# A change to a kernel

A Trainium2 kernel in raw Bass. Each change is traced through the code before it is run; then its result is given, and at the end why.

## The inputs

From the reference program:

~~~python
D_MODEL = 1024
BATCH = 1
SEQ = 512
DEPTH = 2
GRID_W = 64
CTX_LEN = 256
N_MIXERS = 3
N_MOD = 9
EPS = 1e-6
ROPE_BASE = 10000.0
D_FF = 128 * ((8 * D_MODEL + 3 * 128 - 1) // (3 * 128))
MLA_HEADS = D_MODEL // 128
MLA_NOPE = 128
MLA_ROPE = 64
MLA_V = 128
MLA_Q_RANK = 3 * D_MODEL // 8
MLA_KV_RANK = D_MODEL // 4
Q_BLOCK = 128
RET_HEADS = D_MODEL // 256
RET_DK = 256
RET_DV = 512
RET_CHUNK = 128
S5_GROUP = 16
S5_GROUPS = D_MODEL // S5_GROUP
S5_STATE = 64
S5_CHUNK = 128
DT_MIN = 1e-3
DT_MAX = 1e-1
N_MLA = (DEPTH + N_MIXERS - 1) // N_MIXERS
N_RET = (DEPTH + N_MIXERS - 2) // N_MIXERS
N_S5 = (DEPTH + N_MIXERS - 3) // N_MIXERS
kernel_name = 'hybrid_mla_retention_s5_dit'
~~~

The reference program's inputs, by name, type and shape:

~~~text
x: float32 [1, 512, 1024]
c: float32 [1, 1024]
ctx: float32 [1, 256, 1024]
c_ctx: float32 [1024]
ada_w: float32 [2, 1024, 9216]
ada_b: float32 [2, 9216]
norm_g: float32 [2, 3, 1024]
ffn_w_in: float32 [2, 2, 1024, 5632]
ffn_w_out: float32 [2, 2, 2816, 1024]
mla_w_in: float32 [1, 1024, 704]
mla_q_norm: float32 [1, 384]
mla_kv_norm: float32 [1, 256]
mla_w_uq: float32 [1, 384, 1536]
mla_w_ukv: float32 [1, 256, 2048]
mla_q_gain: float32 [1, 192]
mla_k_gain: float32 [1, 192]
mla_w_o: float32 [1, 1024, 1024]
ret_w_in: float32 [1, 1024, 6144]
ret_log1m_gamma: float32 [1, 2, 4]
ret_gn_gain: float32 [1, 2048]
ret_w_o: float32 [1, 2048, 1024]
s5_lam_re: float32 [0, 2, 64, 64]
s5_lam_im: float32 [0, 2, 64, 64]
s5_log_dt: float32 [0, 2, 64]
s5_b_re: float32 [0, 2, 64, 64, 16]
s5_b_im: float32 [0, 2, 64, 64, 16]
s5_c_re: float32 [0, 2, 64, 16, 64]
s5_c_im: float32 [0, 2, 64, 16, 64]
s5_d: float32 [0, 1024]
s5_glu_w: float32 [0, 1024, 2048]
s5_glu_b: float32 [0, 2048]
~~~

## The kernel

This version passes the check below. Parts that the changes do not touch are left out, as marked.

~~~python
from contextlib import ExitStack, contextmanager
import numpy as np
import concourse.bass as bass
from concourse import mybir
F32 = mybir.dt.float32
F32R = mybir.dt.float32r
ACT = mybir.ActivationFunctionType
ALU = mybir.AluOpType
AX_X = mybir.AxisListType.X
P = 128
D = 1024
KD = D // P
S, L = 512, 256
T = S + L
D_FF = P * ((8 * D + 3 * P - 1) // (3 * P))
BLOCKS = D_FF // (2 * P)
UNIT = 2048
N_MOD = 9
EPS = 1e-6
HEADS, NOPE, ROPE, DV = 8, 128, 64, 128
Q_RANK, KV_RANK = 384, 256
PAIRS = HEADS // 2
# ... lines 23 to 34 left out
Y_SETS = ((6, 7), (0, 2), (3, 5))
STREAMS = ((0, S), (S, L))
_cols = {}
_at = 0
for _name, _n in (("c", KD * 2), ("ada_b", 2 * N_MOD * KD), ("norm_g", 6 * KD * 2), ("q_norm", 3), ("kv_norm", 2),
                  ("qg_nope", 1), ("qg_rope", 1), ("kg_nope", 1), ("kg_rope", 1), ("gn", 16), ("log1m", 8)):
# ... lines 41 to 46 stand in the diff
        self.n, self.i, self.per = {}, None, {}
    def ahead(self, sem, n):
        k = self.n.get(sem.name, 0) + n
        if self.i is None or not self.per.get(sem.name):
            return k
        return self.i * self.per[sem.name] + k
    def next(self, sem, n=1):
        v = self.ahead(sem, n)
        self.n[sem.name] = self.n.get(sem.name, 0) + n
        return v
    @contextmanager
    def loop(self, eng, times, per):
        before = dict(self.n)
        self.per = {s.name: v for s, v in per.items()}
        with eng.Fori(0, times) as i:
            self.i = i
            yield i
        took = {k: v - before.get(k, 0) for k, v in self.n.items() if v != before.get(k, 0)}
        assert took == self.per, f"an iteration takes {took}"
        for k, v in took.items():
            self.n[k] = before.get(k, 0) + v * times
        self.i, self.per = None, {}
def build(nc, weights, ada, vecs, consts, x_in, rope_mla, rope_ret, dist_in, out):
    with ExitStack() as ctx:
        def sb(name, shape, dt=F32, where=ctx):
            return where.enter_context(nc.sbuf_tensor(name, shape, dt))
        def sem(name):
            return ctx.enter_context(nc.semaphore(name))
        ps = ctx.enter_context(nc.psum_tensor("ps", [P, 8, 512], F32))
        h = sb("h", [P, KD, T])
        xnh = sb("xnh", [P, KD, T], F32R)
        xnl = sb("xnl", [P, KD, T], F32R)
# ... lines 79 to 88 stand in the diff
        c_act = sb("c_act", [P, KD, 32])
        lg = sb("lg", [P, 5, 8])
        row = sb("row", [P, 3, 2])
        eps = sb("eps", [P, 1])
        def v(name):
# ... lines 94 to 96 left out
        hidh = sb("hidh", [P, 2, 2, T], F32R, ffn_mem)
# ... lines 98 to 102 left out
        ada_rows = sb("ada_rows", [P, ADA_PER, 256], F32, ffn_mem)
        ffn_mem.close()
        mla_mem = ExitStack()
        cqn = sb("cqn", [P, 2, 3, T], F32R, mla_mem)
        ckvn = sb("ckvn", [P, 2, 2, T], F32R, mla_mem)
        krr = sb("krr", [P, 2, T], F32R, mla_mem)
        qrr = sb("qrr", [P, 2, T], F32R, mla_mem)
        qn = sb("qn", [P, 2, 2, T], F32R, mla_mem)
        kn = sb("kn", [P, 2, 2, T], F32R, mla_mem)
# ... lines 112 to 117 stand in the diff
        rk = sb("rk", [P, 2, 2, T], F32R, ret_mem)
        rv = sb("rv", [P, 2, 6, 256], F32R, ret_mem)
        st = sb("st", [P, 2, 6, S], F32R, ret_mem)
        cr = sb("cr", [P, 2, S], F32, ret_mem)
        dist = sb("dist", [P, DIST_W], F32, ret_mem)
        dec = sb("dec", [P, 4, S], F32, ret_mem)
        rt = sb("rt", [P, 3, S], F32, ret_mem)
        rrs = sb("rrs", [P, S], F32, ret_mem)
# ... lines 126 to 133 left out
        loaded, x_loaded = sem("loaded"), sem("x_loaded")
        raw_full = [sem(f"raw_full{s}") for s in range(2)]
        w_hi = [sem(f"w_hi{s}") for s in range(2)]
        w_ready = [sem(f"w_ready{s}") for s in range(2)]
        ada_full = [sem(f"ada_full{s}") for s in range(2)]
        ada_used, ada_part, ada_row = sem("ada_used"), sem("ada_part"), sem("ada_row")
        ada_psum, ada_evac = sem("ada_psum"), sem("ada_evac")
        tab_full = sem("tab_full")
        dve_step = sem("dve_step")
        setup_done = sem("setup_done")
        sq_done, sq_added, ms_full, std_done = sem("sq_done"), sem("sq_added"), sem("ms_full"), sem("std_done")
        rms_ready, rms_full = sem("rms_ready"), sem("rms_full")
        prod_done, xn_hi, xn_ready = sem("prod_done"), sem("xn_hi"), sem("xn_ready")
        glu_full, silu_done, hid_done = sem("glu_full"), sem("silu_done"), sem("hid_done")
# ... lines 148 to 153 stand in the diff
        s_full, max_done, exp_done, p_done = sem("s_full"), sem("max_done"), sem("exp_done"), sem("p_done")
        pt_full, pt_hi, pt_ready = sem("pt_full"), sem("pt_hi"), sem("pt_ready")
        o_full, o_hi, o_ready = sem("o_full"), sem("o_hi"), sem("o_ready")
        lg_ready, lg_step = sem("lg_ready"), sem("lg_step")
        dec_exp, dec_done = sem("dec_exp"), sem("dec_done")
        qk_full, qk_val, qk_hi, qk_ready = sem("qk_full"), sem("qk_val"), sem("qk_hi"), sem("qk_ready")
        sc_full, sc_val, sc_hi, sc_ready = sem("sc_full"), sem("sc_val"), sem("sc_hi"), sem("sc_ready")
        osum_ready, mu_full, cen_done = sem("osum_ready"), sem("mu_full"), sem("cen_done")
        vsq_done, vsq_added, var_full, rstd_done = sem("vsq_done"), sem("vsq_added"), sem("var_full"), sem("rstd_done")
        g_full, g_silu, g_val, g_hi, g_ready = sem("g_full"), sem("g_silu"), sem("g_val"), sem("g_hi"), sem("g_ready")
        stored = sem("stored")
# ... lines 165 to 171 left out
        def _(sp):
            c = Count()
            sp.dma_start(vec[:], vecs).then_inc(loaded, 16)
            sp.dma_start(mats[:], consts).then_inc(loaded, 16)
# ... lines 176 to 178 left out
            with c.loop(sp, (N_UNITS - 2) // 2, {w_ready[0]: 1, w_ready[1]: 1}) as i:
                for s in range(2):
                    sp.wait_ge(w_ready[s], c.next(w_ready[s]))
                    sp.dma_start(raw[:, s, :], weights[bass.ds(i * 2 + (2 + s), 1)].rearrange("u p e -> (u p) e")
                                 ).then_inc(raw_full[s], 16)
            if N_UNITS % 2:
                sp.wait_ge(w_ready[0], c.next(w_ready[0]))
# ... lines 186 to 192 left out
        def _(pool):
# ... lines 194 to 208 left out
            pool.wait_ge(xn_ready, c.next(xn_ready, KD))
            pool.dma_start(cs[:], rope_mla).then_inc(tab_full, 16)
            pool.wait_ge(xn_ready, c.next(xn_ready, KD))
# ... lines 212 to 214 left out
            pool.wait_ge(xn_ready, c.next(xn_ready, 2 * KD))
# ... lines 216 to 218 left out
        def _(pe):
            c = Count()
            mm = nc.tensor.matmul
            def three(dst, lhs, rhs, first, last, rows=slice(0, P)):
                mm(dst, lhs[1][rows], rhs[0][rows], start=first, stop=False)
                mm(dst, lhs[0][rows], rhs[1][rows], start=False, stop=False)
                return mm(dst, lhs[0][rows], rhs[0][rows], start=False, stop=last)
            def w(s, a, n=P):
                return wh[:, s, a:a + n], wl[:, s, a:a + n]
            def xn(k, a, n):
                return xnh[:, k, a:a + n], xnl[:, k, a:a + n]
# ... lines 230 to 239 left out
            def ada_turn():
                pe.wait_ge(ada_row, c.next(ada_row))
                for u in range(ADA_PER):
                    for j in range(2):
                        at = 256 + 4 * u + 2 * j
                        ins = mm(ps[:, 4, at:at + 2], ada_rows[:, u, j * P:j * P + P], pick, start=True, stop=True)
                ins.then_inc(ada_psum, 1)
# ... lines 247 to 253 stand in the diff
                n, m = n_tok // 4, P // halves
                for i in range(halves):
                    for g in range(4):
                        col = 2 * g + i
                        for bank, t0, t1 in ((banks[0], 0, S), (banks[1], S, T)):
                            a, b = max(t0, g * n), min(t1, g * n + n)
                            if a < b:
                                ins = mm(ps[m * i:m * i + m, bank, a - t0:b - t0],
                                         quarter[:, col:col + 1].to_broadcast([P, m]), inv[:, a - g * n:b - g * n],
                                         start=True, stop=True)
                return ins
            def mean_square():
                pe.wait_ge(sq_added, c.next(sq_added, KD))
                quarter_sums(7, L, ssum, T).then_inc(ms_full, 1)
                pe.wait_ge(rms_ready, c.next(rms_ready))
                spread((6, 7), rms, T).then_inc(rms_full, 1)
            def ffn(n_streams, ada_halves, ada_first, slot, gate_units=0):
                streams = STREAMS[:n_streams]
                def up(j, s, first=False, wait_hid=True, y_left=0, wait_ada=False):
                    pe.wait_ge(w_ready[s], c.next(w_ready[s]))
# ... lines 274 to 279 left out
                    if first:
                        for k in range(KD):
                            pe.wait_ge(xn_ready, c.next(xn_ready))
# ... lines 283 to 293 left out
                def down(par, s, tail=False, ada_at=None):
                    pe.wait_ge(w_ready[s], c.next(w_ready[s]))
                    pe.wait_ge(hid_ready, c.next(hid_ready, 2))
                    for m in range(KD):
                        if m in (1, 2) and not tail:
                            pe.wait_ge(hid_done, c.ahead(hid_done, m))
# ... lines 300 to 305 left out
                        ins.then_inc(y_full, 1)
# ... lines 307 to 311 left out
                up(0, s0, first=True, wait_hid=False)
                up(1, s1, wait_hid=False)
                if ada_halves:
                    pe.wait_ge(hid_done, c.ahead(hid_done, 2))
# ... lines 316 to 346 left out
            pe.wait_ge(setup_done, c.next(setup_done))
            for g in range(0, ADA_FIRST - ADA_GATE, ADA_PER):
                ada_batch(g)
            mean_square()
            slot = ffn(2, 2, ADA_0, 0, ADA_GATE)
# ... lines 352 to 389 stand in the diff
            tiles = [(hh, q) for hh in range(2) for q in (4, 5, 0, 1, 2, 3)]
            def scores(n, hh, q):
                if n >= 2:
                    pe.wait_ge(exp_done, c.next(exp_done))
                b = 2 * (n % 2)
                qs = slice(q * P, q * P + P)
                for t0, n_key in (STREAMS if q < 4 else STREAMS[1:]):
                    bank = ps[:, b + (t0 > 0), 0:n_key]
                    ks = slice(t0, t0 + n_key)
# ... lines 399 to 402 left out
            def turn(n, hh, q):
# ... lines 404 to 406 left out
                for kc in (range(6) if q < 4 else (4, 5)):
                    ins = mm(ps[:, 4 + kc // 4, (kc % 4) * P:(kc % 4) * P + P], nrm[:, n % 2, kc * P:kc * P + P],
                             nrm[:, 2, (n % 2) * P:(n % 2) * P + P], start=True, stop=True)
                ins.then_inc(pt_full, 1)
            def weigh(hh, part):
                keys = (4, 5) if part == 2 else range(6)
                q0, bank, at = ((0, 6, 0), (L, 6, L), (L, 7, 0))[part]
                for kc in keys:
                    ins = three(ps[:, bank, at:at + L], (vv[0][:, kc, hh * DV:hh * DV + DV], vv[1][:, kc, hh * DV:hh * DV + DV]),
                                (pt[0][:, kc, q0:q0 + L], pt[1][:, kc, q0:q0 + L]), kc == keys[0], kc == keys[-1])
# ... lines 417 to 472 stand in the diff
                        weigh(hh, 0)
                    if q == 4 and hh == 1:
                        pe.wait_ge(pt_ready, c.ahead(pt_ready, 1))
                        weigh(0, 1)
# ... lines 477 to 483 left out
                for kk, s in enumerate((s0, s1)):
                    pe.wait_ge(w_ready[s], c.next(w_ready[s]))
                    for n_y in range(KD * kk, KD * kk + KD):
# ... lines 487 to 491 left out
                        ins.then_inc(y_full, 1)
# ... lines 493 to 500 left out
            def values(s, banks, first):
                pe.wait_ge(w_ready[s], c.next(w_ready[s]))
                for tc in range(6):
                    if tc == 4:
                        pe.wait_ge(v_ready, c.next(v_ready))
                    at = 256 * (tc % 2)
# ... lines 507 to 509 left out
                    if tc % 2:
                        ins.then_inc(v_full, 1)
                pe.wait_ge(v_ready, c.next(v_ready, 2))
# ... lines 513 to 519 left out
            with c.loop(pe, RET_HEADS, {w_ready[0]: 4, w_ready[1]: 4, v_ready: 6, qk_ready: 2, sc_ready: 6,
                                        osum_ready: 1, cen_done: 1, vsq_added: 4, rms_ready: 1, g_ready: 4, y_added: 16}):
                pe.wait_ge(w_ready[s0], c.next(w_ready[s0]))
                for k in range(KD):
                    pe.wait_ge(xn_ready, xn_before + k + 1)
# ... lines 525 to 527 left out
                pe.wait_ge(w_ready[s1], c.next(w_ready[s1]))
# ... lines 529 to 546 left out
                pe.wait_ge(w_ready[s0], c.next(w_ready[s0]))
                def gate(j, s, bank):
                    for k in range(KD):
                        ins = three(ps[:, bank, :], w(s, k * 256 + (j % 2) * P), xn(k, 0, S), k == 0, k == KD - 1)
# ... lines 551 to 557 stand in the diff
                pe.wait_ge(w_ready[s1], c.next(w_ready[s1]))
                pe.wait_ge(cen_done, c.next(cen_done))
                gate(2, s1, 4)
                pe.wait_ge(rms_ready, c.next(rms_ready))
                spread((1, None), rrs, S).then_inc(rms_full, 1)
                gate(3, s1, 5)
                for half, s in enumerate((s0, s1)):
                    pe.wait_ge(g_ready, c.next(g_ready, 2))
                    pe.wait_ge(w_ready[s], c.next(w_ready[s]))
                    for n_y in range(KD * half, KD * half + KD):
# ... lines 568 to 572 left out
                        ins.then_inc(y_full, 1)
# ... lines 574 to 578 left out
        def _(act):
            c = Count()
            fn = nc.scalar.activation
            def split_hi(s, n=UNIT):
                act.wait_ge(raw_full[s], c.next(raw_full[s], 16))
                fn(wh[:, s, 0:n], raw[:, s, 0:n], ACT.Copy).then_inc(w_hi[s], 1)
            def ada_copy():
                act.wait_ge(ada_used, c.next(ada_used, ADA_PER))
                fn(ada_rows[:].rearrange("p u e -> p (u e)"), ps[:, 1, :], ACT.Copy).then_inc(ada_row, 1)
            def squares(m, wait_h=True):
# ... lines 589 to 592 left out
                fn(act_buf[:, m % 2, :], h[:, m, :], ACT.Square).then_inc(sq_done, 1)
            def norm(layer, k, n_y=None):
# ... lines 595 to 601 left out
                fn(rms[:], ps[:, 7, L:L + T // 4], ACT.Sqrt, bias=eps[:, 0:1], scale=1.0 / D).then_inc(std_done, 1)
# ... lines 603 to 608 left out
            def ffn(n_streams, slot, ada_halves=0, gate_units=0, last=False):
                n_tok = (S, T)[n_streams - 1]
                def up(j, par, s, wait_buf=True, refill=True):
# ... lines 612 to 619 left out
                    fn(hidh[:, par, j, 0:n_tok], act_buf[:, j, 0:n_tok], ACT.Copy).then_inc(hid_hi, 1)
                    if refill:
                        split_hi(s)
                def down(s, refill=True, ada=False):
                    if ada:
                        ada_copy()
                    act.wait_ge(y_full, c.next(y_full, KD))
# ... lines 627 to 664 left out
            act.wait_ge(dve_step, c.next(dve_step, 2))
            fn(c_act[:, :, 0:2], v("c").rearrange("p (k j) -> p k j", j=2), ACT.Silu).then_inc(setup_done, 1)
            fn(lg[:, 0, :], v("log1m"), ACT.Exp).then_inc(lg_step, 1)
            act.wait_ge(lg_step, c.next(lg_step, 2))
            fn(lg[:, 2, :], lg[:, 1, :], ACT.Ln).then_inc(lg_step, 1)
# ... lines 670 to 672 left out
            split_hi(0)
            split_hi(1)
            act.wait_ge(x_loaded, 16)
            norm(0, 0, 0)
            slot = ffn(2, 0, 2, ADA_GATE)
            ada_copy()
# ... lines 679 to 723 stand in the diff
                act.wait_ge(max_done, c.next(max_done))
                b, e = n % 2, n % 2
                cols = (0, T) if q < 4 else (S, T)
                flat = ps[:, 2 * b:2 * b + 2, :].rearrange("p b t -> p (b t)")
                fn(nrm[:, e, cols[0]:cols[1]], flat[:, cols[0]:cols[1]], ACT.Exp, bias=row[:, 0, b:b + 1],
                   accum_out=row[:, 1, b:b + 1]).then_inc(exp_done, 1)
            def turned(n, hh, q):
                act.wait_ge(pt_full, c.next(pt_full))
                if q < 4:
                    fn(pt[0][:, 0:4, q * P:q * P + P], ps[:, 4, :].rearrange("p (k q) -> p k q", k=4), ACT.Copy)
                q0 = q * P if q < 4 else L + (q - 4) * P
                fn(pt[0][:, 4:6, q0:q0 + P], ps[:, 5, 0:256].rearrange("p (k q) -> p k q", k=2), ACT.Copy
                   ).then_inc(pt_hi, 1)
            def attended(hh, context):
                act.wait_ge(o_full, c.next(o_full))
# ... lines 739 to 770 stand in the diff
                        exponent(n + 1, *tiles[n + 1])
                    if q == 1:
                        attended(hh, 1)
# ... lines 774 to 779 stand in the diff
                    split_hi(s)
            norm(0, 2, 2 * KD * PAIRS)
            slot = ffn(2, slot, 2)
            norm(1, 0)
# ... lines 784 to 787 left out
            def part(wait, done, dst, src):
                act.wait_ge(wait, c.next(wait))
                fn(dst, src, ACT.Copy).then_inc(done, 1)
            with c.loop(act, RET_HEADS, {dec_done: 1, qk_full: 2, qk_val: 4, v_full: 6, sc_val: 6, o_full: 4, cen_done: 1,
# ... lines 792 to 796 left out
                fn(rt_flat[:, 0:640], rt_flat[:, 0:640], ACT.Exp).then_inc(dec_exp, 1)
# ... lines 798 to 804 left out
                fn(rk[:, 0, 1, S:T], ps[:, 5, 0:L], ACT.Copy).then_inc(qk_hi, 1)
# ... lines 806 to 818 left out
                for j in range(4):
                    if j >= 2:
                        act.wait_ge(vsq_added, c.next(vsq_added))
                    fn(rt[:, j % 2, :], dec[:, j, :], ACT.Square).then_inc(vsq_done, 1)
                c.next(vsq_added, 2)
                act.wait_ge(var_full, c.next(var_full))
                fn(rrs[:, 0:P], ps[:, 1, 0:P], ACT.Sqrt, bias=eps[:, 0:1], scale=1.0 / RET_DV).then_inc(rstd_done, 1)
                for j in range(4):
                    act.wait_ge(g_full, c.next(g_full))
                    fn(rt[:, 2, :], ps[:, 2 + j, :], ACT.Silu).then_inc(g_silu, 1)
# ... lines 829 to 831 left out
                for s in (s0, s1):
                    act.wait_ge(y_full, c.next(y_full, KD))
# ... lines 834 to 837 left out
        def _(dve):
            c = Count()
            tt, ts, stt = nc.vector.tensor_tensor, nc.vector.tensor_scalar, nc.vector.scalar_tensor_tensor
            def split_lo(s, n=UNIT):
                dve.wait_ge(w_hi[s], c.next(w_hi[s]))
                tt(wl[:, s, 0:n], raw[:, s, 0:n], wh[:, s, 0:n].bitcast(F32), ALU.subtract).then_inc(w_ready[s], 1)
            def step(ins):
                ins.then_inc(dve_step, 1)
                dve.wait_ge(dve_step, c.next(dve_step))
            def ada_out(chunk, n=ADA_PER):
                dve.wait_ge(ada_psum, c.next(ada_psum))
                b0 = _cols["ada_b"][0]
                at = slice(chunk, chunk + 2 * n) if isinstance(chunk, int) else bass.ds(chunk, 2 * n)
                bias = vec[:, b0:b0 + 2 * N_MOD * KD].rearrange("p (k j) -> p k j", j=1)[:, at, :]
# ... lines 852 to 855 left out
            def coefs(layer, k):
                g0 = _cols["norm_g"][0] + (layer * 3 + k) * 2 * KD
                gain = vec[:, g0:g0 + 2 * KD].rearrange("p (k j) -> p k j", j=2)
# ... lines 859 to 895 left out
            def add_y(m, n_streams, n_y=None):
                n_y = m if n_y is None else n_y
                dve.wait_ge(y_full, c.next(y_full))
                for i, (t0, n) in enumerate(STREAMS[:n_streams]):
                    bank = Y_SETS[n_y % 3][i]
# ... lines 901 to 903 left out
            def ffn(n_streams, slot, ada_halves=0, ada_first=0, gate_units=0, last=False):
# ... lines 905 to 932 left out
                if gate_units:
                    dve.wait_ge(ada_evac, c.ahead(ada_evac, gate_units // ADA_PER))
# ... lines 935 to 967 left out
            ts(lg[:, 1, :], lg[:, 0, :], -1.0, 1.0, ALU.mult, ALU.add).then_inc(lg_step, 1)
# ... lines 969 to 979 left out
            split_lo(0)
            split_lo(1)
            norm(0, 0, sums=True, gate=False)
            slot = ffn(2, 0, 2, ADA_0, ADA_GATE)
            ada_out(2 * (ADA_1 - ADA_PER))
            dve.wait_ge(ada_evac, c.next(ada_evac, ADA_GATE // ADA_PER + BLOCKS + 1))
            norm(0, 1)
# ... lines 987 to 999 stand in the diff
                tt(dst, src, hi_part.bitcast(F32), ALU.subtract).then_inc(item_ready, 1)
            def rotated(i):
                dve.wait_ge(item_swapped, c.next(item_swapped))
# ... lines 1003 to 1027 stand in the diff
                dve.wait_ge(s_full, c.next(s_full))
                b = n % 2
                cols = (0, T) if q < 4 else (S, T)
                flat = ps[:, 2 * b:2 * b + 2, :].rearrange("p b t -> p (b t)")
                nc.vector.tensor_reduce(row[:, 0, b:b + 1], flat[:, cols[0]:cols[1]], AX_X, ALU.max, negate=True
                                        ).then_inc(max_done, 1)
            def diagonal(n, hh, q):
# ... lines 1035 to 1037 left out
                ts(nrm[:, 2, b * P:b * P + P], ident, row[:, 2, b:b + 1], None, ALU.mult).then_inc(p_done, 1)
            def turned(n, hh, q):
                dve.wait_ge(pt_hi, c.next(pt_hi))
# ... lines 1041 to 1043 left out
                q0 = q * P if q < 4 else L + (q - 4) * P
                tt(pt[1][:, 4:6, q0:q0 + P], ps[:, 5, 0:256].rearrange("p (k q) -> p k q", k=2),
                   pt[0][:, 4:6, q0:q0 + P].bitcast(F32), ALU.subtract).then_inc(pt_ready, 1)
            def attended(hh, context):
                dve.wait_ge(o_hi, c.next(o_hi))
                t0, n = STREAMS[context]
                tt(oo[1][:, hh, t0:t0 + n], ps[:, 6 + context, 0:n], oo[0][:, hh, t0:t0 + n].bitcast(F32),
# ... lines 1051 to 1083 stand in the diff
                        maximum(n + 1, *tiles[n + 1])
                    if q == 1:
                        attended(hh, 1)
# ... lines 1087 to 1092 stand in the diff
                    if n_y == KD + 1:
                        split_lo(s0)
                split_lo(s1)
            norm(0, 2, sums=True)
            slot = ffn(2, slot, 2, ADA_1)
# ... lines 1098 to 1107 left out
            with c.loop(dve, RET_HEADS, {dec_exp: 1, qk_full: 2, qk_hi: 5, v_hi: 6, qk_ready: 2, sc_ready: 6, sc_full: 6, sc_hi: 6, o_full: 4,
# ... lines 1109 to 1115 left out
                ts(rt_flat[:, 0:640], dist[:, 256:DIST_W], -float(S), nlgb, ALU.add, ALU.mult).then_inc(dec_done, 1)
# ... lines 1117 to 1144 left out
                def value(t, bank):
                    dve.wait_ge(v_hi, c.next(v_hi))
                    tt(rv[:, 1, 2 * t:2 * t + 2, :], two_tiles(bank), rv[:, 0, 2 * t:2 * t + 2, :].bitcast(F32),
                       ALU.subtract).then_inc(v_ready, 1)
# ... lines 1149 to 1179 left out
                for j in range(4):
# ... lines 1181 to 1183 left out
                    else:
                        dve.wait_ge(vsq_added, c.next(vsq_added))
                        tt(rrs[:], rrs[:], rt[:, j % 2, :], ALU.add).then_inc(vsq_added, 1)
                c.next(vsq_added)
                dve.wait_ge(rstd_done, c.next(rstd_done))
                nc.vector.reciprocal(rrs[:, 0:P], rrs[:, 0:P]).then_inc(rms_ready, 1)
                dve.wait_ge(rms_full, c.next(rms_full))
                for j in range(4):
# ... lines 1192 to 1194 left out
                    tt(dec[:, j, :], dec[:, j, :], rt[:, 2, :], ALU.mult).then_inc(g_val, 1)
# ... lines 1196 to 1224 left out
def _mla_units(w_in, w_uq, w_ukv, w_o):
    w_in = np.concatenate([w_in, w_in[:, Q_RANK + KV_RANK:]], 1)
# ... lines 1227 to 1236 left out
def _ret_units(w_in, w_o):
    hdk, hdv = RET_HEADS * RET_DK, RET_HEADS * RET_DV
    u = _chunks(w_in, 256)
    q, k, val, gate = u[:4], u[4:8], u[8:16], u[16:24]
    o = _rows(w_o, 2)
    order = []
    for n in range(RET_HEADS):
        order += [q[n], k[n], val[2 * n], val[2 * n + 1], gate[2 * n], gate[2 * n + 1], o[2 * n], o[2 * n + 1]]
    return order
def _angles(pos, dim):
# ... lines 1247 to 1262 stand in the diff
    sign = np.where((np.arange(64) & 16) == 0, -1.0, 1.0).astype(np.float32)[:, None]
    rope = np.stack([np.cos(ang), np.sin(ang) * sign], 1)
    rope = np.concatenate([rope, rope], 0).astype(np.float32)
    ang = _angles(pos, RET_DK).T
    ret = np.stack([np.cos(ang), np.sin(ang)], 1).astype(np.float32)
    dist = (np.arange(DIST_W)[None, :] - 384 - np.arange(P)[:, None]).astype(np.float32)
    return mats, rope, ret, dist
def kernel(**inputs):
# ... lines 1271 to 1286 left out
        return np.repeat(col(x), 2, axis=1)
# ... lines 1288 to 1295 left out
    mats, rope, ret, dist = _tables()
# ... lines 1297 to 1305 left out
~~~

## The check

Each version is built for the chip and then run in the instruction-level simulator with its race detector on. The run must end, and the outputs must be finite and agree with the reference within bounds. A version can fail by a data race, a semaphore race, a deadlock, NaN or inf, wrong values, a read of memory that it has not written, or a refusal by the build. The simulator fills memory that was never written with NaN and refuses most reads of bytes that still belong to an earlier tile.

## Change 1, to the kernel above

~~~diff
--- before.py
+++ after.py
@@ -41,6 +41,7 @@
     _cols[_name] = (_at, _at + _n)
     _at += _n
 N_VEC = _at
+N_MATS = 2 * P + 74
 DIST_W = 896
 class Count:
     def __init__(self):
@@ -79,10 +80,11 @@
         raw = sb("raw", [P, 2, UNIT])
         wh = sb("wh", [P, 2, UNIT], F32R)
         wl = sb("wl", [P, 2, UNIT], F32R)
-        mats = sb("mats", [P, 4 * P + 10])
-        ones, ones64, swap, ident = (mats[:, i * P:i * P + P] for i in range(4))
-        pick = mats[:, 4 * P:4 * P + 2]
-        quarter = mats[:, 4 * P + 2:4 * P + 10]
+        mats = sb("mats", [P, N_MATS])
+        swap, ident = mats[:, 0:P], mats[:, P:2 * P]
+        ones, ones64 = mats[:, 2 * P:2 * P + 32], mats[:, 2 * P + 32:2 * P + 64]
+        pick = mats[:, 2 * P + 64:2 * P + 66]
+        quarter = mats[:, 2 * P + 66:N_MATS]
         vec = sb("vec", [P, N_VEC])
         mods = sb("mods", [P, 2 * N_MOD * KD, 2])
         coef = sb("coef", [P, 2, KD, 2])
@@ -112,6 +114,7 @@
         cs = sb("cs", [P, 2, S], F32, mla_mem)
         sqb = sb("sqb", [P, T], F32, mla_mem)
         nrm = sb("nrm", [P, 3, T], F32, mla_mem)
+        irms = sb("irms", [P, T // 4], F32, mla_mem)
         mla_mem.close()
         ret_mem = ExitStack()
         rq = sb("rq", [P, 2, 2, S], F32R, ret_mem)
@@ -148,6 +151,7 @@
         hid_hi, hid_ready = sem("hid_hi"), sem("hid_ready")
         y_full, y_added = sem("y_full"), sem("y_added")
         item_full, item_sq, item_ms, item_std = sem("item_full"), sem("item_sq"), sem("item_ms"), sem("item_std")
+        item_inv, item_rms = sem("item_inv"), sem("item_rms")
         item_v, item_swapped, item_rot = sem("item_v"), sem("item_swapped"), sem("item_rot")
         item_hi, item_ready = sem("item_hi"), sem("item_ready")
         v_full, v_hi, v_ready = sem("v_full"), sem("v_hi"), sem("v_ready")
@@ -247,7 +251,7 @@
             def quarter_sums(bank, at, sq, n_tok, first=True, last=True, mat=ones):
                 n = n_tok // 4
                 for g in range(4):
-                    ins = mm(ps[32 * g:32 * g + 32, bank, at:at + n], mat[:, 48:80], sq[:, g * n:g * n + n],
+                    ins = mm(ps[32 * g:32 * g + 32, bank, at:at + n], mat, sq[:, g * n:g * n + n],
                              start=first, stop=last)
                 return ins
             def spread(banks, inv, n_tok, halves=1):
@@ -352,38 +356,47 @@
             ada_batch(ADA_1 - ADA_PER)
             mean_square()
             sets = ((0, 1), (2, 3), (4, 5))
-            def project(n_item, lhs, rhs, ks, s=None, first=False):
-                if n_item >= 3:
-                    pe.wait_ge(item_v, c.next(item_v))
+            def project(n_item, lhs, rhs, ks):
                 for i, (t0, n) in enumerate(STREAMS):
                     for k in range(ks):
-                        if first and i == 0:
-                            pe.wait_ge(xn_ready, c.next(xn_ready))
                         ins = three(ps[:, sets[n_item % 3][i], 0:n], lhs(k), rhs(k, t0, n), k == 0, k == ks - 1)
                 ins.then_inc(item_full, 1)
+            def item_sum(bank, at=L, first=True, last=True, mat=ones):
+                pe.wait_ge(item_sq, c.next(item_sq))
+                quarter_sums(bank, at, sqb, T, first, last, mat).then_inc(item_ms, 1)
+            def item_spread(halves=1):
+                pe.wait_ge(item_inv, c.next(item_inv))
+                spread((6, 7), irms[:], T, halves).then_inc(item_rms, 1)
             def w_in(s, j):
                 return lambda k: w(s, k * 256 + j * P)
             s0, s1 = slot, 1 - slot
             pe.wait_ge(w_ready[s0], c.next(w_ready[s0]))
-            for n_item in range(6):
-                s = (s0, s1, s0)[n_item // 2]
-                if n_item in (2, 4):
-                    pe.wait_ge(w_ready[s], c.next(w_ready[s]))
-                project(n_item, w_in(s, n_item % 2), xn, KD, first=(n_item == 0))
-                if n_item in (0, 1, 2):
-                    pe.wait_ge(item_sq, c.next(item_sq))
-                    mm(ps[:, 6, :], ones, sqb[:, 0:S], start=(n_item == 0), stop=(n_item == 2))
-                    mm(ps[:, 7, 0:L], ones, sqb[:, S:T], start=(n_item == 0), stop=(n_item == 2)).then_inc(item_ms, 1)
-                if n_item in (3, 4, 5):
-                    pe.wait_ge(item_sq, c.next(item_sq))
-                    if n_item in (3, 5):
-                        pe.wait_ge(item_std, c.next(item_std))
-                    mat = ones64 if n_item == 5 else ones
-                    mm(ps[:, 6, :], mat, sqb[:, 0:S], start=(n_item != 4), stop=(n_item != 3))
-                    mm(ps[:, 7, 0:L], mat, sqb[:, S:T], start=(n_item != 4), stop=(n_item != 3)).then_inc(item_ms, 1)
-            pe.wait_ge(item_std, c.ahead(item_std, 1))
+            for k in range(KD):
+                pe.wait_ge(xn_ready, c.next(xn_ready))
+                for n_item in range(2):
+                    for i, (t0, n) in enumerate(STREAMS):
+                        ins = three(ps[:, sets[n_item][i], 0:n], w_in(s0, n_item)(k), xn(k, t0, n), k == 0, k == KD - 1)
+                    if k == KD - 1:
+                        ins.then_inc(item_full, 1)
+            item_sum(6, 0, True, False)
+            pe.wait_ge(w_ready[s1], c.next(w_ready[s1]))
+            project(2, w_in(s1, 0), xn, KD)
+            item_sum(6, 0, False, False)
+            item_sum(6, 0, False, True)
+            item_spread()
+            project(3, w_in(s1, 1), xn, KD)
+            pe.wait_ge(w_ready[s0], c.next(w_ready[s0]))
+            project(4, w_in(s0, 0), xn, KD)
+            item_sum(3, L, True, False)
+            project(5, w_in(s0, 1), xn, KD)
+            item_sum(3, L, False, True)
             pe.wait_ge(item_v, c.next(item_v, 3))
-            mm(ps[:, 6, :], swap, nrm[:, 2, 0:S], start=True, stop=True).then_inc(item_swapped, 1)
+            item_spread()
+            item_sum(5)
+            pe.wait_ge(item_v, c.next(item_v, 2))
+            item_spread()
+            pe.wait_ge(item_v, c.next(item_v))
+            mm(ps[:, 6, :], swap, nrm[:, 0, 0:S], start=True, stop=True).then_inc(item_swapped, 1)
             pe.wait_ge(item_ready, c.next(item_ready, 6))
             c.next(item_rot)
             slot = s1
@@ -417,56 +430,55 @@
                 if part:
                     ins.then_inc(o_full, 1)
             s0, s1 = slot, 1 - slot
-            with c.loop(pe, PAIRS, {w_ready[0]: 2, w_ready[1]: 2, item_v: 5, item_sq: 5, item_std: 5,
+            with c.loop(pe, PAIRS, {w_ready[0]: 2, w_ready[1]: 2, item_v: 5, item_sq: 5, item_inv: 5,
                                     item_ready: 5, item_rot: 1, v_ready: 3, exp_done: 12, p_done: 12, pt_ready: 12, o_ready: 4,
                                     y_added: 16}):
                 pe.wait_ge(w_ready[s0], c.next(w_ready[s0]))
                 cq = lambda k, t0, n: (cqn[:, 0, k, t0:t0 + n], cqn[:, 1, k, t0:t0 + n])
                 ckv = lambda k, t0, n: (ckvn[:, 0, k, t0:t0 + n], ckvn[:, 1, k, t0:t0 + n])
-                def head_sum(mat):
-                    pe.wait_ge(item_std, c.next(item_std))
-                    pe.wait_ge(item_sq, c.next(item_sq))
-                    mm(ps[:, 6, :], mat, sqb[:, 0:S], start=True, stop=True)
-                    mm(ps[:, 7, 0:L], mat, sqb[:, S:T], start=True, stop=True).then_inc(item_ms, 1)
                 project(0, lambda k: w(s0, k * 384 + 256), cq, 3)
                 project(1, lambda k: w(s0, k * 384), cq, 3)
-                head_sum(ones64)
+                item_sum(1, mat=ones64)
                 project(2, lambda k: w(s0, k * 384 + 128), cq, 3)
-                pe.wait_ge(item_std, c.ahead(item_std, 1))
+                item_spread(halves=2)
+                item_sum(3)
+                pe.wait_ge(w_ready[s1], c.next(w_ready[s1]))
                 pe.wait_ge(item_v, c.next(item_v))
                 mm(ps[:, 6, :], swap, nrm[:, 0, 0:S], start=True, stop=True).then_inc(item_swapped, 1)
+                project(3, lambda k: w(s1, k * 512), ckv, 2)
                 pe.wait_ge(item_rot, c.next(item_rot))
-                head_sum(ones)
-                pe.wait_ge(w_ready[s1], c.next(w_ready[s1]))
-                for i, (t0, n) in enumerate(STREAMS):
-                    for k in range(2):
-                        ins = three(ps[:, sets[0][i], 0:n], w(s1, k * 512), ckv(k, t0, n), k == 0, k == 1)
-                ins.then_inc(item_full, 1)
-                head_sum(ones)
+                item_spread()
+                item_sum(5)
+                project(4, lambda k: w(s1, k * 512 + P), ckv, 2)
                 pe.wait_ge(item_v, c.next(item_v))
-                for i, (t0, n) in enumerate(STREAMS):
-                    for k in range(2):
-                        ins = three(ps[:, sets[1][i], 0:n], w(s1, k * 512 + P), ckv(k, t0, n), k == 0, k == 1)
-                ins.then_inc(item_full, 1)
-                head_sum(ones)
+                item_spread()
+                item_sum(1)
+                def value(t):
+                    for tc in (2 * t, 2 * t + 1):
+                        at = 256 * (tc % 2)
+                        for k in range(2):
+                            ins = three(ps[:, 4 + t % 2, at:at + 256], ckv(k, tc * P, P), w(s1, k * 512 + 256, 256),
+                                        k == 0, k == 1)
+                    ins.then_inc(v_full, 1)
+                value(0)
                 pe.wait_ge(item_v, c.next(item_v))
-                for tc in range(6):
-                    if tc == 4:
-                        head_sum(ones)
-                        pe.wait_ge(v_ready, c.next(v_ready))
-                    at = 256 * (tc % 2)
-                    for k in range(2):
-                        ins = three(ps[:, 4 + tc // 2 % 2, at:at + 256], ckv(k, tc * P, P), w(s1, k * 512 + 256, 256),
-                                    k == 0, k == 1)
-                    if tc % 2:
-                        ins.then_inc(v_full, 1)
-                c.next(item_v, 2)
-                pe.wait_ge(item_ready, c.next(item_ready, 5))
-                pe.wait_ge(v_ready, c.next(v_ready, 2))
+                item_spread()
+                item_sum(3)
+                value(1)
+                pe.wait_ge(v_ready, c.next(v_ready))
+                value(2)
+                pe.wait_ge(item_v, c.next(item_v))
+                item_spread()
+                pe.wait_ge(item_ready, c.next(item_ready, 4))
                 scores(0, *tiles[0])
                 for n, (hh, q) in enumerate(tiles):
+                    if n == 5:
+                        pe.wait_ge(item_ready, c.next(item_ready))
                     if n + 1 < len(tiles):
                         scores(n + 1, *tiles[n + 1])
+                    if n == 0:
+                        pe.wait_ge(v_ready, c.next(v_ready, 2))
+                        pe.wait_ge(item_v, c.next(item_v))
                     if q == 1:
                         weigh(hh, 2)
                     if q == 3:
@@ -551,7 +563,7 @@
                     ins.then_inc(g_full, 1)
                 gate(0, s0, 2)
                 pe.wait_ge(osum_ready, c.next(osum_ready))
-                mm(ps[:, 0, :], ones, rrs[:], start=True, stop=True).then_inc(mu_full, 1)
+                mm(ps[:, 0, :], ones[:, 0:1].to_broadcast([P, P]), rrs[:], start=True, stop=True).then_inc(mu_full, 1)
                 gate(1, s0, 3)
                 pe.wait_ge(vsq_added, c.next(vsq_added, 4))
                 quarter_sums(1, 0, rrs, S).then_inc(var_full, 1)
@@ -679,45 +691,47 @@
             norm(0, 1)
             s0, s1 = slot, 1 - slot
             sets = ((0, 1), (2, 3), (4, 5))
-            def square(n_item, wait_sq=True):
+            def square(n_item, row, n_ready=0):
                 act.wait_ge(item_full, c.next(item_full))
-                if wait_sq:
+                if n_ready:
+                    act.wait_ge(item_ready, c.next(item_ready, n_ready))
+                if c.n.get(item_ms.name):
                     act.wait_ge(item_ms, c.ahead(item_ms, 0))
+                fn(nrm[:, row, 0:S], ps[:, sets[n_item % 3][0], :], ACT.Copy)
+                fn(nrm[:, row, S:T], ps[:, sets[n_item % 3][1], 0:L], ACT.Copy)
                 fn(sqb[:, 0:S], ps[:, sets[n_item % 3][0], :], ACT.Square)
                 fn(sqb[:, S:T], ps[:, sets[n_item % 3][1], 0:L], ACT.Square).then_inc(item_sq, 1)
-            def root(i, dim, n_ms=1):
+            def root(dim, bank, at=L, n_ms=1):
                 act.wait_ge(item_ms, c.next(item_ms, n_ms))
-                fn(nrm[:, i, 0:S], ps[:, 6, :], ACT.Sqrt, bias=eps[:, 0:1], scale=1.0 / dim)
-                fn(nrm[:, i, S:T], ps[:, 7, 0:L], ACT.Sqrt, bias=eps[:, 0:1], scale=1.0 / dim).then_inc(item_std, 1)
-            def hi(dst, src, wait=item_v, rot=False):
+                fn(irms[:], ps[:, bank, at:at + T // 4], ACT.Sqrt, bias=eps[:, 0:1], scale=1.0 / dim
+                   ).then_inc(item_std, 1)
+            def hi(dst, src, wait=item_v):
                 act.wait_ge(wait, c.next(wait))
                 fn(dst, src, ACT.Copy).then_inc(item_hi, 1)
-            square(0, False)
+            square(0, 1)
             c.next(item_ms)
-            act.wait_ge(item_ms, c.ahead(item_ms, 0))
-            square(1, False)
+            square(1, 2)
             split_hi(s0)
             c.next(item_ms)
-            act.wait_ge(item_ms, c.ahead(item_ms, 0))
-            square(2, False)
-            root(0, Q_RANK)
+            square(2, 0)
+            root(Q_RANK, 6, 0)
             for k in range(3):
                 hi(cqn[:, 0, k, :], nrm[:, (1, 2, 0)[k], :])
                 if k == 0:
-                    square(3, False)
+                    square(3, 1, 1)
                     split_hi(s1)
                 if k == 1:
                     c.next(item_ms)
-                    act.wait_ge(item_ms, c.ahead(item_ms, 0))
-                    square(4, False)
-            root(1, KV_RANK)
-            hi(ckvn[:, 0, 0, :], nrm[:, 2, :])
-            square(5, False)
+                    square(4, 2, 1)
+            root(KV_RANK, 3)
+            square(5, 0, 1)
             split_hi(s0)
-            hi(ckvn[:, 0, 1, :], nrm[:, 1, :])
-            root(2, ROPE)
+            hi(ckvn[:, 0, 0, :], nrm[:, 1, :])
+            hi(ckvn[:, 0, 1, :], nrm[:, 2, :])
+            root(2 * ROPE, 5)
             c.next(item_v)
-            hi(krr[:, 0, :], nrm[:, 2, :], item_rot)
+            hi(krr[:, 0, :], nrm[:, 0, :], item_rot)
+            act.wait_ge(item_ready, c.next(item_ready, 3))
             slot = s1
             tiles = [(hh, q) for hh in range(2) for q in (4, 5, 0, 1, 2, 3)]
             def exponent(n, hh, q):
@@ -739,32 +753,32 @@
                 t0, n = STREAMS[context]
                 fn(oo[0][:, hh, t0:t0 + n], ps[:, 6 + context, 0:n], ACT.Copy).then_inc(o_hi, 1)
             s0, s1 = slot, 1 - slot
-            with c.loop(act, PAIRS, {item_full: 5, item_ms: 5, item_v: 5, item_rot: 1, v_full: 3, max_done: 12,
+            with c.loop(act, PAIRS, {item_full: 5, item_ms: 5, item_v: 5, item_ready: 5, item_rot: 1, v_full: 3, max_done: 12,
                                      pt_full: 12, o_full: 4, y_full: 16, raw_full[0]: 32, raw_full[1]: 32}):
-                square(0)
-                root(0, ROPE)
-                square(1, False)
+                square(0, 0)
+                root(ROPE, 1)
+                square(1, 1)
+                root(NOPE, 3)
+                square(2, 2)
+                split_hi(s0, 1024)
                 c.next(item_v)
                 hi(qrr[:, 0, :], nrm[:, 0, :], item_rot)
-                root(1, NOPE)
-                square(2, False)
-                split_hi(s0, 1024)
+                root(NOPE, 5)
                 hi(qn[:, 0, 0, :], nrm[:, 1, :])
-                root(2, NOPE)
-                square(3, False)
+                square(3, 0, 1)
+                root(NOPE, 1)
                 hi(qn[:, 0, 1, :], nrm[:, 2, :])
-                root(0, NOPE)
-                square(4, False)
-                hi(kn[:, 0, 0, :], nrm[:, 0, :])
+                square(4, 1, 1)
                 def value(t):
                     act.wait_ge(v_full, c.next(v_full))
                     fn(vv[0][:, 2 * t:2 * t + 2, :], two_tiles(4 + t % 2), ACT.Copy).then_inc(v_hi, 1)
                 value(0)
+                root(NOPE, 3)
                 value(1)
-                root(1, NOPE)
+                hi(kn[:, 0, 0, :], nrm[:, 0, :])
+                value(2)
                 hi(kn[:, 0, 1, :], nrm[:, 1, :])
-                value(2)
-                split_hi(s1, 1024)
+                c.next(item_ready, 3)
                 exponent(0, *tiles[0])
                 for n, (hh, q) in enumerate(tiles):
                     if n + 1 < len(tiles):
@@ -774,6 +788,8 @@
                     if q == 4 and hh == 1:
                         attended(0, 0)
                     turned(n, hh, q)
+                    if n == 1:
+                        split_hi(s1, 1024)
                 attended(1, 0)
                 for s in (s0, s1):
                     act.wait_ge(y_full, c.next(y_full, KD))
@@ -987,13 +1003,15 @@
             s0, s1 = slot, 1 - slot
             sets = ((0, 1), (2, 3), (4, 5))
             gate_cols = {n: v(n) for n in ("q_norm", "kv_norm", "qg_nope", "qg_rope", "kg_nope", "kg_rope")}
-            def inverse(i):
+            def inverse():
                 dve.wait_ge(item_std, c.next(item_std))
-                step(nc.vector.reciprocal(nrm[:, i, :], nrm[:, i, :]))
-            def scaled(n_item, i_rms, i_out, gain):
+                nc.vector.reciprocal(irms[:], irms[:]).then_inc(item_inv, 1)
+            def scaled(row, gain, spread=True):
+                if spread:
+                    dve.wait_ge(item_rms, c.next(item_rms))
                 for i, (t0, n) in enumerate(STREAMS):
-                    ins = stt(out=nrm[:, i_out, t0:t0 + n], in0=ps[:, sets[n_item % 3][i], 0:n], scalar=gain,
-                              in1=nrm[:, i_rms, t0:t0 + n], op0=ALU.mult, op1=ALU.mult)
+                    ins = stt(out=nrm[:, row, t0:t0 + n], in0=nrm[:, row, t0:t0 + n], scalar=gain,
+                              in1=ps[:, 6 + i, 0:n], op0=ALU.mult, op1=ALU.mult)
                 ins.then_inc(item_v, 1)
             def lo(dst, hi_part, src):
                 dve.wait_ge(item_hi, c.next(item_hi))
@@ -1003,25 +1021,26 @@
                 tt(nrm[:, i, 0:S], nrm[:, i, 0:S], cs[:, 0, :], ALU.mult)
                 step(tt(ps[:, 6, :], ps[:, 6, :], cs[:, 1, :], ALU.mult))
                 tt(nrm[:, i, 0:S], nrm[:, i, 0:S], ps[:, 6, :], ALU.add).then_inc(item_rot, 1)
-            inverse(0)
+            split_lo(s0)
+            inverse()
             g = gate_cols["q_norm"]
             for k, i_out in enumerate((1, 2, 0)):
-                scaled(k, 0, i_out, g[:, k:k + 1])
-                lo(cqn[:, 1, k, :], cqn[:, 0, k, :], nrm[:, i_out, :])
-                if k == 1:
-                    split_lo(s0)
+                scaled(i_out, g[:, k:k + 1], k == 0)
+                if k:
+                    lo(cqn[:, 1, k - 1, :], cqn[:, 0, k - 1, :], nrm[:, k, :])
             split_lo(s1)
-            inverse(1)
+            lo(cqn[:, 1, 2, :], cqn[:, 0, 2, :], nrm[:, 0, :])
+            inverse()
             g = gate_cols["kv_norm"]
-            for k, i_out in enumerate((2, 1)):
-                scaled(3 + k, 1, i_out, g[:, k:k + 1])
+            for k, i_out in enumerate((1, 2)):
+                scaled(i_out, g[:, k:k + 1], k == 0)
                 lo(ckvn[:, 1, k, :], ckvn[:, 0, k, :], nrm[:, i_out, :])
             split_lo(s0)
-            inverse(2)
-            scaled(5, 2, 2, gate_cols["kg_rope"])
+            inverse()
+            scaled(0, gate_cols["kg_rope"])
             dve.wait_ge(tab_full, 16)
-            rotated(2)
-            lo(krr[:, 1, :], krr[:, 0, :], nrm[:, 2, :])
+            rotated(0)
+            lo(krr[:, 1, :], krr[:, 0, :], nrm[:, 0, :])
             slot = s1
             tiles = [(hh, q) for hh in range(2) for q in (4, 5, 0, 1, 2, 3)]
             def maximum(n, hh, q):
@@ -1051,33 +1070,33 @@
                    ALU.subtract).then_inc(o_ready, 1)
             s0, s1 = slot, 1 - slot
             with c.loop(dve, PAIRS, {item_std: 5, item_hi: 5, item_swapped: 1, v_hi: 3, s_full: 12, exp_done: 12,
-                                     pt_hi: 12, o_hi: 4, y_full: 16, w_hi[0]: 2, w_hi[1]: 2, dve_step: 5 + 1 + 12}):
-                inverse(0)
-                scaled(0, 0, 0, gate_cols["qg_rope"])
+                                     pt_hi: 12, o_hi: 4, y_full: 16, w_hi[0]: 2, w_hi[1]: 2, item_rms: 5,
+                                     dve_step: 1 + 12}):
+                inverse()
+                scaled(0, gate_cols["qg_rope"])
+                inverse()
                 rotated(0)
                 lo(qrr[:, 1, :], qrr[:, 0, :], nrm[:, 0, :])
-                inverse(1)
-                scaled(1, 1, 1, gate_cols["qg_nope"])
+                scaled(1, gate_cols["qg_nope"])
+                inverse()
                 lo(qn[:, 1, 0, :], qn[:, 0, 0, :], nrm[:, 1, :])
-                inverse(2)
-                scaled(2, 2, 2, gate_cols["qg_nope"])
-                split_lo(s0, 1024)
+                scaled(2, gate_cols["qg_nope"])
+                inverse()
                 lo(qn[:, 1, 1, :], qn[:, 0, 1, :], nrm[:, 2, :])
-                inverse(0)
-                scaled(3, 0, 0, gate_cols["kg_nope"])
-                lo(kn[:, 1, 0, :], kn[:, 0, 0, :], nrm[:, 0, :])
                 def value(t):
                     dve.wait_ge(v_hi, c.next(v_hi))
                     tt(vv[1][:, 2 * t:2 * t + 2, :], two_tiles(4 + t % 2), vv[0][:, 2 * t:2 * t + 2, :].bitcast(F32),
                        ALU.subtract).then_inc(v_ready, 1)
                 value(0)
+                scaled(0, gate_cols["kg_nope"])
+                inverse()
                 value(1)
-                inverse(1)
-                scaled(4, 1, 1, gate_cols["kg_nope"])
+                lo(kn[:, 1, 0, :], kn[:, 0, 0, :], nrm[:, 0, :])
+                split_lo(s0, 1024)
+                scaled(1, gate_cols["kg_nope"])
+                value(2)
+                maximum(0, *tiles[0])
                 lo(kn[:, 1, 1, :], kn[:, 0, 1, :], nrm[:, 1, :])
-                value(2)
-                split_lo(s1, 1024)
-                maximum(0, *tiles[0])
                 for n, (hh, q) in enumerate(tiles):
                     diagonal(n, hh, q)
                     if n + 1 < len(tiles):
@@ -1087,6 +1106,8 @@
                     if q == 4 and hh == 1:
                         attended(0, 0)
                     turned(n, hh, q)
+                    if n == 1:
+                        split_lo(s1, 1024)
                 attended(1, 0)
                 for n_y in range(2 * KD):
                     add_y(n_y % KD, 2, n_y)
@@ -1247,16 +1268,16 @@
     inv = (np.float32(10000.0) ** (-np.arange(0, dim, 2, dtype=np.float32) / np.float32(dim))).astype(np.float32)
     return pos.astype(np.float32)[:, None] * inv[None, :]
 def _tables():
-    mats = np.zeros((P, 4 * P + 10), np.float32)
-    mats[:, 0:P] = 1.0
-    mats[:64, P:P + 64] = mats[64:, P + 64:2 * P] = 1.0
+    mats = np.zeros((P, N_MATS), np.float32)
+    mats[:, 2 * P:2 * P + 32] = 1.0
+    mats[:64, 2 * P + 32:2 * P + 48] = mats[64:, 2 * P + 48:2 * P + 64] = 1.0
     for p in range(P):
-        mats[p ^ 16, 2 * P + p] = 1.0
-        mats[p, 3 * P + p] = 1.0
+        mats[p ^ 16, p] = 1.0
+        mats[p, P + p] = 1.0
         if p % 32 < 2:
-            mats[p, 4 * P + p % 32] = 1.0
+            mats[p, 2 * P + 64 + p % 32] = 1.0
         if p % 16 == 0:
-            mats[p, 4 * P + 2 + p // 16] = 1.0
+            mats[p, 2 * P + 66 + p // 16] = 1.0
     pos = np.arange(S)
     a_row, a_col = _angles(pos // 64, 32), _angles(pos % 64, 32)
     ang = np.concatenate([a_row, a_row, a_col, a_col], 1).T
~~~

### Trace

1. Hunks in order.
- `N_MATS = 330`. `mats` shrinks from 522 to 330 words; `ones` and `ones64` become 32 wide, and `swap`, `ident`, `pick`, `quarter` move.
- New `irms` [P,192] in `mla_mem`; new semaphores `item_inv`, `item_rms`.
- `quarter_sums` takes `mat` whole.
- PE before the loop: items 0 and 1 run k-major. Sums go to bank 6 columns 0:192, then banks 3 and 5 from column 256; spreads go to banks 6 and 7.
- PE loop: sums go to banks 1, 3, 5, 1, 3, with five spreads. V turns and waits move.
- Retention mean: lhsT becomes a broadcast column.
- ACT: `square` also copies the item to a `nrm` row, `root` fills `irms`, and `split_hi(s1, 1024)` moves to n == 1.
- DVE: `inverse` works on `irms`, `scaled` multiplies a `nrm` row in place by banks 6 and 7, and the `lo` calls and splits are reordered.
- `_tables` follows the new layout.

2. Space. `mats` loses 192 words, 768 bytes per partition, and `irms` adds 192 words, 768 bytes. With 32-byte rounding, 2112 - 1344 = 768 and 768 is 24*32. The MLA-time total therefore does not grow, and the other regions shrink.

3. Table layout. `swap` is 0:128 (`mats[p ^ 16, p]`), `ident` 128:256, `ones` 256:288, `ones64` 288:320, `pick` 320:322, `quarter` 322:330. `_tables` writes exactly these. The declaration of the DRAM tensor is left out, so its shape cannot be read. The retention use `ones[:, 0:1].to_broadcast([P, P])` reads a column of 1.0.

4. Does the half-and-half sum survive the spread? With `ones64`, output rows 32g+0..15 hold the sum over partitions 0:64 and rows 32g+16..31 the sum over 64:128. `spread(..., halves=2)` uses `col = 2*g + i`, and `quarter` column c selects partition 16c: 32g for i=0, 32g+16 for i=1. It writes partitions 0:64 and 64:128. For n=192, g=2 covers 384:576: bank 6 columns 384:512 from `inv` 0:128, bank 7 columns 0:64 from `inv` 128:192. Correct. For the shared rope key, `ones` sums 128 rows that `_mla_units` duplicates, and `root(2 * ROPE, 5)` divides by 128.

5. Accumulation bits. A start clears a whole bank's bits in the written quadrants (Trainium skill, PSUM page). The k-major items use four different banks. Bank 6 gets three sums flagged (True,False), (False,False), (False,True), with nothing else written there meanwhile. Bank 3 gets item 4 finished, then `item_sum(3, L, True, False)`, then the closing sum. Between them only project(5) runs, on banks 4 and 5. Data of the finished item 4 is not cleared.

6. Can that bank 3 sum collide with ACT reading item 4? `square(4, 2, 1)` follows `c.next(item_ms)`, so it waits for item_ms 4, which is that very sum. The closing sum waits for item_sq 5, after the square. Ordered in both directions.

7. Run before the loop. PE finishes items 0 and 1 after xn_ready 16, so earlier norm reads of banks 6 and 7 and of the aliased FFN memory are over. ACT: square 0 to row 1, ms 1, square 1 to row 2, split_hi(s0) after item_full 2, ms 2, square 2 to row 0, root on ms 3. DVE: split_lo(s0), inverse, item_inv 1. PE spreads, and DVE scales rows 1, 2, 0 (item_v 1..3). The shifted `lo(cqn[:, 1, k - 1, :], ..., nrm[:, k, :])` gives row 1 for k=1 and row 2 for k=2; the last one takes row 0. These match `(1, 2, 0)`.

8. Rows rewritten: square 3 needs item_ready 1 (row 1 free), square 4 needs 2 (row 2), square 5 needs 3 (row 0). Circular? DVE's split_lo(s1) needs split_hi(s1) after square 3, whose item_full 4 follows spread 1. item_ready 2 comes before that split, and needs only hi 2, issued before square 4. item_ready 3 needs hi 3, before square 5. No cycle. Totals: item_v on PE 3+2+1=6; item_ready on ACT 1+1+1+3=6; DVE produces 3+2+1=6.

9. Loop order, first trip. PE: p0, p1, sum sq1, p2, spread inv1, sum sq2, v1, swap, p3, rot, spread inv2, sum sq3, p4, v2, spread inv3, sum sq4, V0, v3, spread inv4, sum sq5, V1, v_ready 1, V2, v4, spread inv5, item_ready 4, scores. ACT: sq1, root, sq2, root, sq3, hi qrr, root, hi qn0, sq4 (item_ready 1), root, hi qn1, sq5 (item_ready 2), V0, root, V1, hi kn0, V2, hi kn1. DVE: inv1, scaled, inv2, rotate, lo, scaled, inv3, lo, scaled, inv4, lo, V0, scaled, inv5, V1, lo kn0, scaled, V2, maximum, lo kn1. Each wait's producer stands earlier on its engine, without a ring: `maximum(0)` needs scores(0), which needs only item_ready 4, and kn1's `lo` is the fifth.

10. `irms` overwritten early? Root 2 waits for ms 2, whose sum PE issues after spread 1. TensorE matmuls complete in order, so ms 2 covers that read. Roots 3, 4 and 5 follow spreads 2, 3 and 4 in the same way. The next trip's root follows its own later sum.

11. Banks in the loop. p3 rewrites 0 and 1 after sq1 and inv1 (root 1 finished with bank 1). p4 rewrites 2 and 3 after inv2. V0 on bank 4 follows sq3; V1 on bank 5 follows inv3. Scores on bank 1 follow inv4, and scores(1) on bank 3 follows inv5. Banks 6 and 7 are re-spread after v1 plus rot, then v2, v3, v4. `weigh` comes after the n == 0 wait for v5, and `turn` on banks 4 and 5 after v_ready 3 there.

12. Does `c.next(item_ready, 3)` on ACT, a count without a wait, leave `nrm` exposed? exponent(0) writes row 0 after max_done 1, incremented by DVE after `lo` kn0. exponent(1) writes row 1 after max_done 2, and maximum(1) is issued after `lo` kn1. The VectorE queue is strict FIFO, and the later instruction's completion covers the earlier read. PE reads kn1 first in scores(6), behind the n == 5 wait.

13. Next trip: square(0, 0) writes row 0 after item_full, and PE's turns precede project(0). Loop totals: item_v 5 on PE (1+1+1+1+1) and on ACT; item_ready 5 on PE (4+1) and ACT (1+1+3); item_ms 5; item_rms 5; dve_step 1+12. Each agrees with its dictionary. How the waits for y_added's count of 16 are placed is left out, but the first spread now also waits for DVE's item_inv, after its add_y calls.

14. Weights. split_hi(s1) at n == 1 follows pt_full 2, after all PE reads of slot s1. `split_lo` follows w_hi. PE wants this w_ready[s1] only in the output projection. split_hi(s0) follows item_full 3, after p2.

15. Operand legality. `scaled` has one PSUM tensor input and one SBUF, with an SBUF scalar. The copies to `nrm` are fp32. The parameter name `row` shadows only locally. `scaled` reads a `nrm` row after item_rms, whose chain runs back through item_std to the copies on ACT.

16. Weighing: no fault found. The riskiest access is root's rewrite of the single `irms` while PE may still spread it. It is closed by `act.wait_ge(item_ms, c.next(item_ms, n_ms))`, since each sum is issued behind the previous spread. What remains is the left-out DRAM declaration and y waits. The forecast is a pass.

Verdict before the run: it passes the check (chance of passing: 87 in 100).

### Result

The version passed the check.

## Why change 1 passed

A near version failed with a data race:

~~~text
PsumBankConflict: PSUM bank conflict (core 0): Activation READ(ps) and the earlier PE WRITE(ps) both use PSUM bank 3, partitions 0-31, and nothing orders them: the earlier instruction is PE instruction #3804 and engine Activation is only synchronized with PE instructions through #3803.
Prior Instruction I-1688 :  PE Matmult wait:S[item_sq]>=4 out=[dt.float32@ps_set+1792:[[4096, 32], [1, 192]]] in=[dt.float32@sqb_set:[[768, 128], [1, 192]], dt.float32@mats_set+256:[[330, 128], [1, 32]]] start_tensor_calc=True stop_tensor_calc=False tile_size=(128, 32) tile_position=(0, 0) 
[cut]
~~~

From that version to this one:

~~~diff
--- before.py
+++ after.py
@@ -696,8 +696,8 @@
                 if n_ready:
                     act.wait_ge(item_ready, c.next(item_ready, n_ready))
+                if c.n.get(item_ms.name):
+                    act.wait_ge(item_ms, c.ahead(item_ms, 0))
                 fn(nrm[:, row, 0:S], ps[:, sets[n_item % 3][0], :], ACT.Copy)
                 fn(nrm[:, row, S:T], ps[:, sets[n_item % 3][1], 0:L], ACT.Copy)
-                if c.n.get(item_ms.name):
-                    act.wait_ge(item_ms, c.ahead(item_ms, 0))
                 fn(sqb[:, 0:S], ps[:, sets[n_item % 3][0], :], ACT.Square)
                 fn(sqb[:, S:T], ps[:, sets[n_item % 3][1], 0:L], ACT.Square).then_inc(item_sq, 1)
~~~

Item 4 is projected into banks 2 and 3 (`sets[1]`). Directly after `project(4, ...)`, PE issues `item_sum(3, L, True, False)`, the sum for item 3, into columns 256:448 of bank 3. ACT is then free to read item 4 from bank 3, since `item_full` 5 is raised before the sum.

The skill's PSUM page gives the rule: two engines on one bank and quadrant collide even at disjoint columns. In `square`, the wait `act.wait_ge(item_ms, c.ahead(item_ms, 0))` now stands before every PSUM read. For `square(4, 2, 1)` the count is 4, after the two early `c.next(item_ms)`, root's count and the one at `k == 1`. `item_ms` 4 is raised by that very sum. The closing sum waits for `item_sq` 5, so it follows ACT's reads.

The near version made both copies into `nrm` before that wait. Its message fits: the PE write waits for `item_sq` 4 and starts at word 1792 = 3*512 + 256, and ACT is synchronised only through the PE instruction just before it. The ACT read is not printed as an instruction; it is likely the second copy, `ps[:, sets[n_item % 3][1], 0:L]`. On a chip the two accesses could overlap in time and collide; this was not run there.

The trace in hindsight. Step 6 decided it: it asked about exactly the pair in the near version's message and closed it with `item_ms` 4 one way and `item_sq` 5 the other. Step 16 names the single `irms` as the riskiest access, yet step 6's bank 3 is where the near version broke. Step 3's unseen DRAM declaration and step 13's unseen placement of the `y_added` waits rested on left-out lines; so did the 12 diagonal steps in `dve_step: 1 + 12` and the reads inside `scores` used in step 12. The pass settles these doubts for the simulator only.

To carry over. When a change puts a small matmul result into unused columns of a bank that still holds another item, check that every read of that item on the other engine, including newly added copies, stands behind the wait for that matmul, or that the matmul waits for that read.
